# A change to a kernel

A Trainium2 kernel in raw Bass. Each change is traced through the code before it is run; then its result is given, and at the end why.

## The inputs

From the reference program:

~~~python
D_MODEL = 1024
BATCH = 1
SEQ = 512
DEPTH = 1
MEM_LEN = 256
ROPE_THETA = 500000.0
EPS = 1e-6
NEG = -1e30
Q_BLOCK = 128
N_BRANCH = 3
BRANCH_WIDTH = 512
A_HEADS = 8
A_HEAD_DIM = 64
A_ROT = A_HEAD_DIM // 4
IDX_HEADS = 8
IDX_DIM = 64
IDX_ROT = IDX_DIM // 4
TOPK_MAX = 256
B_HEADS = 8
B_NOPE = 64
B_ROPE = 32
B_VDIM = 64
B_QK = B_NOPE + B_ROPE
B_Q_RANK = 384
B_KV_RANK = 256
M_HEADS = 4
M_HEAD_DIM = 128
SPLITS = (
    A_HEADS * A_HEAD_DIM,
    A_HEADS * A_HEAD_DIM,
    A_HEADS * A_HEAD_DIM,
    IDX_HEADS * IDX_DIM,
    IDX_DIM,
    IDX_HEADS,
    BRANCH_WIDTH,
    B_Q_RANK,
    B_KV_RANK,
    B_ROPE,
    BRANCH_WIDTH,
    M_HEADS * M_HEAD_DIM,
    BRANCH_WIDTH,
    N_BRANCH * D_MODEL,
)
D_IN = (4 * A_HEADS * A_HEAD_DIM + IDX_DIM + IDX_HEADS + BRANCH_WIDTH
        + B_Q_RANK + B_KV_RANK + B_ROPE + BRANCH_WIDTH
        + M_HEADS * M_HEAD_DIM + BRANCH_WIDTH + N_BRANCH * D_MODEL)
POOL_WINDOWS = (2, 4, 8, 16)
N_HEADS = 16
def setup_inputs(seed=0):
    out = dict(first_inputs(seed))
    for name, value in second_inputs(seed + 1).items():
        if name != "x":
            out[name + "_2"] = value
    return out
def setup_inputs(seed=0):
    import zlib
    import numpy as np
    out = dict(_drawn_inputs(seed))
    spreads = {}
    factors = {'g_norm': 8.0,
     'g_qn_a': 8.0,
     'g_kn_a': 8.0,
     'g_cq': 8.0,
     'g_ckv': 8.0,
     'g_qn_b': 8.0,
     'g_kn_b': 8.0,
     'g_mem': 8.0,
     'g_qn_m': 8.0,
     'g_kn_m': 8.0,
     'pe_k_2': 64.0,
     'pe_v_2': 30.28,
     'norm_mix_2': 8.0,
     'w_in_2': 5.917,
     'w_pool_2': 6.052,
     'pool_scale_2': 8.0,
     'w_ck1_2': 8.0,
     'w_ck2_2': 8.0,
     'w_cv1_2': 8.0,
     'w_cv2_2': 8.0,
     'w_proj_pool_2': 6.054,
     'w_proj_nsa_2': 8.0,
     'w_out_2': 5.795,
     'norm_mlp_2': 64.0,
     'w_ff1_2': 8.0,
     'w_ff2_2': 8.0}
    for name, (base, spread) in spreads.items():
        noise = np.random.default_rng([zlib.crc32(name.encode()), seed]).standard_normal(out[name].shape)
        drawn = base * np.exp(spread * noise) if base else spread * noise
        out[name] = __import__('jax').numpy.asarray(drawn.astype(out[name].dtype))
    for name, factor in factors.items():
        out[name] = (out[name] * factor).astype(out[name].dtype)
    return out
~~~

## The kernel

This version passes the check below. Parts that the changes do not touch are left out, as marked.

~~~python
from contextlib import ExitStack
import numpy as np
import concourse.bass as bass
from concourse import mybir
ALU = mybir.AluOpType
ACT = mybir.ActivationFunctionType
AX = mybir.AxisListType
F32 = mybir.dt.float32
F32R = mybir.dt.float32r
I32 = mybir.dt.int32
P = 128
S = 512
TT = S // P
D = 1024
KT = D // P
NEG = -1e30
TAKEN = -3e38
BIG = 3e38
EPS = 1e-6
TOPK = 128
TWO_PI = 2 * np.pi
ROUND = 1.5 * 2.0 ** 23
PI_LOW = 3.1415925
QA, KA, VA, QI, KI, WI, ZA, CQ, CKV, KR, ZB, QM, ZM, GATES = (
    0, 512, 1024, 1536, 2048, 2112, 2120, 2632, 3016, 3272, 3304, 3816, 4328, 4840)
IN1_W = GATES // 10
KVB, QB, KB, YTA, YTB, YTM = 0, 1024, 1792, 2760, ZB, ZM
GATED, MERGED, XRES = 512, 1536, 3816
U2, Q2, KC2, VC2, KS2, VS2, KW2, VW2, GN2, GATES2 = (
    0, 512, 1536, 1664, 1792, 1920, 2048, 2176, 2304, 2352)
IN2_W = GATES2 // 6
W1C = 2352
POOLC, WPOOLC = 3376, 3648
GATED2 = 512
NCMP = 31
HEADS = 8
# ... lines 37 to 44 stand in the diff
CMP_SHIFT, CMP_EXP, CMP_SUM, CMP_NORM, CMP_T = (3, 24), (4, 25), (5, 26), (6, 27), (8, 40)
SCORE_BANKS = (0, 1, 6, 7)
PAIR_GATE0, PAIR_UQ, PAIR_UKV, PAIR_GATE1, PAIR_MERGE, PAIR_OUT1, PAIR_IN2, PAIR_M2, PAIR_OUT2, PAIR_FF = (
    48, 52, 54, 58, 54, 90, 98, 122, 150, 158)
RING = 4
IN1_AT, IN1_COL, MEM_AT = (0, 1, 2, 3, 4, 5, 8, 9, 10, 11), (3, 4, 0, 1, 2, 5, 6, 7, 8, 9), (6, 7)
STRIP_GATE0, STRIP_UQ, STRIP_UKV, STRIP_GATE1, STRIP_MERGE, STRIP_OUT1, STRIP_IN2, STRIP_M2, STRIP_OUT2, STRIP_FF = (
    12, 13, 14, 17, 16, 28, 30, 36, 44, 46)
STRIPS = ("A" * 12 + "D" + "AAAA" + "D" + "DD" + "DDDD" * 2 + "DD" + "A" * 6 + "D" * 8 + "DD"
          + "D" + "DDD" * 7 + "DD")
PAIRS_OF = [4] * 13 + [2, 1, 2, 1] + [4] + [2, 2] + [4, 4, 2, 2] * 2 + [4] * 8 + [4, 4, 2, 2, 4, 4, 4, 4] + [4, 4] + [4] + [4, 2, 2] * 7 + [2, 2]
GROUPS = {}
GROUP_OF = []
for _name, _n, _who in (
        ("vec", 1, "A"), ("vec2", 1, "A"), ("mem", 4, "AD"), ("iq", 4, "AD"), ("ik", 1, "AD"), ("r1", 1, "A"),
        ("aq", 4, "A"), ("ak", 4, "A"), ("cq", 3, "AD"), ("ckv", 2, "AD"),
        ("b0", 8, "A"), ("b1", 8, ("A", "D")), ("mq", 4, "A"), ("mk", 2, "A"),
        ("ck", 1, "D"), ("cv", 1, "D"), ("rb", 1, "A"),
        ("ckh", 1, "D"), ("cvh", 1, "D"), ("ckt", 1, "A"), ("cvt", 1, "A"),
        ("kcmp", 1, "D"), ("vcmp", 1, "D"), ("pd", 4, "A"), ("kct", 1, "A"), ("py", 4, "A"),
        ("n0", 6, "AD"), ("n1", 6, "AD"), ("end", 0, "")):
    GROUPS[_name] = len(GROUP_OF)
    GROUP_OF += [_who] * _n if isinstance(_who, str) else list(_who) * (_n // 2)
LOW_GROUPS = ("iq", "ik", "r1", "cq", "ckv", "rb", "ckt", "cvt", "kcmp", "vcmp", "py", "n0")
def group_bank(name, n):
    return (2 if name in LOW_GROUPS else 6) + (GROUPS[name] + n) % 2
def strip_banks(s):
    first = 4 * ((s + (s <= STRIP_GATE1)) % 2)
    return slice(first, first + 4)
def groups_emptied(who, through):
    return sum(who in g for g in GROUP_OF[:through + 1])
def strip_end(s):
    return sum(PAIRS_OF[:s + 1])
def strips_emptied(who, through):
    return sum(who == g for g in STRIPS[:through + 1])
def at(i, count):
    if isinstance(i, int):
        return count(i)
    step = count(2) - count(1)
    return i * step + (count(1) - step)
def wait(eng, sem, value):
    if not isinstance(value, int) or value > 0:
        eng.wait_ge(sem, value)
def constants():
    p = np.arange(P)
    out = {"ident": np.eye(P)}
    causal = np.zeros((P, S))
    causal[:, S - P:] = np.where(p[None, :] <= p[:, None], 0.0, NEG)
    out["causal"] = causal
    inva = 500000.0 ** (-np.arange(0, 16, 2) / 16)
    invb = 500000.0 ** (-np.arange(0, 32, 2) / 32)
    out["inv"] = np.tile(np.concatenate([inva, invb])[None], (P, 1))
    pos = (np.arange(TT)[None, :] * P + p[:, None]).astype(np.float64)
    inv2 = 10000.0 ** (-np.arange(0, 64, 2) / 64)
    ang = (pos[:, :, None].astype(np.float32) * inv2.astype(np.float32)).astype(np.float64)
    out["cos2"], out["sin2"] = np.cos(ang).reshape(P, -1), np.sin(ang).reshape(P, -1)
    end = p * 16 + 31
    angc = (end[:, None].astype(np.float32) * inv2.astype(np.float32)).astype(np.float64)
    out["cosc"], out["sinc"] = np.cos(angc), np.sin(angc)
    end = np.arange(NCMP) * 16 + 31
    cmask = np.full((P, TT, 32), NEG)
    cmask[:, :, :NCMP] = np.where(end[None, None, :] <= pos[:, :, None], 0.0, NEG)
    out["cmask"] = cmask.reshape(P, -1)
    out["anyc"] = (pos >= 31).astype(np.float64)
    first, rest, halo = (np.zeros((P, 4, n)) for n in (P, P, 16))
    for g, w in enumerate(WINDOWS):
        for t in range(P):
            lo = max(0, t - w + 1)
            first[lo:t + 1, g, t] += 1.0 / min(t + 1, w)
            rest[lo:t + 1, g, t] += 1.0 / w
            first[t, g, t] -= 1.0
# ... lines 116 to 121 left out
def two_block_kernel(
# ... lines 123 to 126 left out
    with ExitStack() as ctx:
# ... lines 128 to 231 left out
        sums = place("sums", [P, 8])
        rsum = place("rsum", [P, 8])
# ... lines 234 to 237 left out
        probs_c = proj[:, :, POOLC:POOLC + 256]
# ... lines 239 to 246 left out
        bank = [ctx.enter_context(nc.psum_tensor(f"bank{i}", [P, 512], F32)) for i in range(8)]
        VEC = dict(norm=0, mem=8, qb=16, kb=17, qa=18, ka=19, qm=20, km=21,
                   mix=22, mlp=30, pool=38, cq=42, ckv=45, pek=47, pev=63)
        names = (
# ... lines 251 to 257 left out
            "scores", "masked", "exps", "rsums", "normed", "probs_t", "copied_a", "copied_d", "applied", "o_emptied",
            "cmp_scores", "cmp_evicted", "cmp_turned", "cmp_taken", "cmp_shifted", "cmp_exp", "cmp_rsum", "cmp_normed", "cmp_t", "cmp_copied_a", "cmp_copied_d",
# ... lines 260 to 262 left out
        sem = {n: ctx.enter_context(nc.semaphore(n)) for n in names}
        landed = [ctx.enter_context(nc.semaphore(f"landed{i}")) for i in range(RING)]
        UNITS, PASSES = [], []
        STAGE_UNITS, STAGE_PASSES = {}, {}
        def add_pass(stage, units, **empty):
            STAGE_UNITS.setdefault(stage, [len(UNITS), 0])
            STAGE_PASSES.setdefault(stage, [len(PASSES), 0])
            for j, u in enumerate(units):
                UNITS.append(dict(dict(start=True, stop=True, gate=None, k_lo=None), **u,
                                  pas=len(PASSES), first=j == 0, last=j == len(units) - 1))
            PASSES.append(dict(last=len(UNITS) - 1, **empty))
            STAGE_UNITS[stage][1] = len(UNITS)
# ... lines 275 to 288 left out
        for pair in range(HEADS // 2):
            add_pass("a", [unit(h, i, q=q_t[half_rows(h), pair, i * P:(i + 1) * P],
                                k=k_t[half_rows(h), pair, 0:(i + 1) * P], mask=allow_mask(i), n=(i + 1) * P,
                                v=[proj[:, t, VA + 64 * h:VA + 64 * h + 64] for t in range(i + 1)], scale=64 ** -0.5)
                           for i in LARGE_SMALL for h in (2 * pair, 2 * pair + 1)],
# ... lines 294 to 306 left out
        def nsa_unit(g, pair, i, kind, odd):
            h = 2 * pair + odd
            u = dict(q=queries2[g][h][:, i * P:(i + 1) * P], scale=64 ** -0.5, start=i == LARGE_SMALL[0] and kind == 1, stop=kind == 2,
# ... lines 310 to 315 left out
        for g in range(2):
            for pair in range(HEADS // 2):
                add_pass("n", [nsa_unit(g, pair, i, kind, odd)
                               for large, small in (LARGE_SMALL[0:2], LARGE_SMALL[2:4])
                               for kind in (1, 2) for i in (large, small) for odd in range(2)],
                         z=None, y=proj[:, pair, Q2 + S * g:Q2 + S * g + S])
        def sc_slots(stage):
            if stage == "a":
                more = [proj[:, t, QA:QA + S] for t in range(4)]
            elif stage == "n":
# ... lines 326 to 329 left out
        def prob_slots(stage):
# ... lines 331 to 333 left out
            elif stage == "n":
# ... lines 335 to 341 left out
        ORDER["n"].insert(ORDER["n"].index(p_n + CMP_KEYS), "keys")
        ORDER["n"].insert(ORDER["n"].index(p_n + CMP_ROWS), "rows")
        def entry(stage, pos):
            order = ORDER[stage]
            return order[pos] if 0 <= pos < len(order) else None
        def is_step(e):
            return e is not None and e not in ("keys", "rows")
        def applied_at(stage, pos):
            if stage not in TOGETHER:
# ... lines 351 to 353 left out
            return [p for p in (entry(stage, q) for q in both) if is_step(p)]
        def turns_first(stage, pos):
            return stage in TOGETHER and pos % 2 == 0
# ... lines 357 to 367 left out
        def _(sp):
# ... lines 369 to 449 left out
            for j in range(6):
                c = (j + 3) % 6 * IN2_W
                for q in range(4):
# ... lines 453 to 459 left out
                    elif j == 2:
                        sp.dma_start(w1v[:, 4 * q:4 * q + 4, :],
                                     w_cv1_2[0, S * q:S * q + S, :].rearrange("(l p) c -> p l c", p=P)).then_inc(sem["w1v_in"], 16)
                    elif j == 3 and q == 0:
                        for k, w in enumerate((w_ck2_2, w_cv2_2)):
                            sp.dma_start(wc2[:, k], w[0].rearrange("(j p) c -> p j c", p=P)).then_inc(sem["wc2_in"], 16)
                    elif j == 3 and q == 1:
                        sp.dma_start(proj[:, 0:4, POOLC:POOLC + 272], pool_d).then_inc(sem["pool_in"], 16)
                    elif j == 3 and q == 2:
                        sp.dma_start(proj[:, 0:4, WPOOLC:WPOOLC + P], w_pool_2[0].rearrange("g c d -> c g d"))\
                          .then_inc(sem["wpool_in"], 16)
                    elif j == 4:
# ... lines 472 to 479 left out
            sp.wait_ge(sem["applied"], len(UNITS))
# ... lines 481 to 506 left out
        def _(pool):
# ... lines 508 to 530 left out
            def attention(stage):
                slots, SC = sc_slots(stage), SC_OF[stage]
                u0 = STAGE_UNITS[stage][0]
                for u in range(*STAGE_UNITS[stage]):
                    w = UNITS[u]
                    if stage == "n" and u - u0 in (2 * CMP_NORM[0], 2 * CMP_NORM[1]):
                        g = CMP_NORM.index((u - u0) // 2)
# ... lines 538 to 543 left out
                    v = slots[u % SC][:, 0:w["n"]]
                    pool.wait_ge(sem["rsums"], u // 2 + 1)
                    gate = 1.0 if w["gate"] is None else w["gate"]
                    pool.tensor_scalar(v, v, rsum[:, u % SC:u % SC + 1], gate, ALU.mult, ALU.mult)\
                        .then_inc(sem["normed"], 1)
# ... lines 549 to 593 left out
        def _(pe):
# ... lines 595 to 598 left out
            def group(name, n, work):
# ... lines 600 to 604 left out
                work(bank[group_bank(name, n)]).then_inc(sem["group_done"], 1)
            def enter_strips(name, passes):
# ... lines 607 to 609 left out
                wait(pe, sem["o_emptied"], passes)
# ... lines 611 to 629 left out
            def strip_products(s, p0, tiles, halves, kt0, x_parts, width, feature_major, first=True, last=True,
                               tok=TT, before=None):
                x_hi, x_lo = x_parts
                for q in range(tiles):
# ... lines 634 to 637 left out
                    for kk in range(n_half):
# ... lines 639 to 643 left out
                        for b in range(tok):
                            dst = bank[strip_banks(s)][b]
# ... lines 646 to 672 left out
            def turn_x(r, k):
# ... lines 674 to 677 left out
                transposes([(proj[:, t, XRES + P * k:XRES + P * k + P], P, P) for t in range(TT)])(bank[k if r else k % 4])\
# ... lines 679 to 685 left out
            def raw_parts(r):
                def before(kt):
# ... lines 688 to 697 left out
                    if r == 2 and kt == 7:
                        pe.wait_ge(sem["r_spread"], 2)
                        transposes([(r_cols[:, t, :], P, P) for t in range(TT)])(bank[4]).then_inc(sem["r_turned"], 1)
                return before
            def scores(u, b):
                w = UNITS[u]
                o = bank[b][:, 0:w["k"].shape[-1]]
# ... lines 705 to 708 left out
            def step_scores(stage, pos):
                p, banks = entry(stage, pos), score_banks(stage, pos)
# ... lines 711 to 744 left out
            def index_scores(part):
                def before(kt):
                    if kt == 2:
                        strip_left(2 + part)
                    if kt >= 2:
                        for n in (12 * part + 2 * kt - 4, 12 * part + 2 * kt - 3):
# ... lines 751 to 753 left out
                            o, q = bank[4 * (1 - part) + n % 4][:, 0:(i + 1) * P], q_parts[:, h, i * P:(i + 1) * P]
# ... lines 755 to 757 left out
            def turn_z(n, first):
                pe.wait_ge(sem["z_ready"], n + 1)
                wait(pe, sem["zt_emptied"], 4 * n)
                c = (ZA, ZB, ZM)[n]
                for k in range(4):
                    transposes([(proj[:, t, c + P * k:c + P * k + P], P, P) for t in range(TT)])(bank[first + k])\
# ... lines 764 to 816 left out
            def turn(u, src):
                n_all = UNITS[u]["n"]
                for t in range(-(-n_all // P)):
                    n = min(P, n_all - t * P)
                    ins = pe.transpose(bank[2 + u % 2][0:n, t * P:(t + 1) * P], src[:, t * P:t * P + n], ident)
                ins.then_inc(sem["probs_t"], 1)
            def apply_tile(u, t, src):
                w = UNITS[u]
                nt = len(w["v"])
                n = min(P, w["n"] - t * P)
                ins = pe.matmul(bank[4 + w["pas"] % 2][w["rows"], w["cols"]], w["v"][t], src[0:n, t * P:(t + 1) * P],
# ... lines 828 to 830 left out
            def compressed_keys(g, banks):
                for quad in range(2):
                    for j in range(4):
                        ins = pe.matmul(bank[banks[quad]][32 * j:32 * j + 32, :], kc_t[:, g, :],
                                        queries2[g][4 * quad + j].bitcast(F32), start=True, stop=True, skip_group_check=True)
                    ins.then_inc(sem["cmp_scores"], 1)
            def compressed_rows(g, banks):
                for quad in range(2):
                    pe.wait_ge(sem["cmp_evicted"], 2 * g + quad + 1)
                    transposes([(cmp_rows[:, quad, i * P:i * P + P], P, P) for i in range(TT)])(bank[banks[quad]])\
                        .then_inc(sem["cmp_turned"], 1)
            def turn_compressed(g, quad, first_pass):
# ... lines 843 to 845 left out
                else:
                    pe.wait_ge(sem["cmp_copied_a"], g + 1)
                for i in range(TT):
                    ins = pe.transpose(bank[4 + (first_pass + 1) % 2][:, i * P:(i + 1) * P],
                                       proj[:, i, KC2 + P * quad:KC2 + P * quad + P], ident)
                ins.then_inc(sem["cmp_t"], 1)
            def apply_compressed(g, k, pas):
                pe.wait_ge(sem["cmp_copied_a"], g + 1)
                pe.wait_ge(sem["cmp_copied_d"], g + 1)
                quad, half_ = k // 2, k % 2
                pe.matmul(bank[4 + pas % 2][:], v_c[:, 2 * g + half_, :], probs_c[:, :, P * quad:P * quad + P],
                          start=False, stop=False, skip_group_check=True)
            def turn_step(stage, pos):
                p, sc_of, SC = entry(stage, pos), sc_slots(stage), SC_OF[stage]
                if is_step(p):
                    wait_copied(pe, 2 * p - 2)
                    wait_copied(pe, 2 * p - 1)
                    for u in (2 * p, 2 * p + 1):
                        pe.wait_ge(sem["normed"], u + 1)
                        turn(u, sc_of[u % SC])
            def attention(stage):
                p0, p1 = pairs_in(stage)
                prob_of = prob_slots(stage)
                LAG_T = LAG_T_OF[stage]
                LAG_PV = LAG_T + 1
                nsa = stage == "n"
                entrance = {"a": (STRIP_GATE0, 3, 4, 1), "b0": (STRIP_GATE1, 2, 3, 2),
                            "n": (STRIP_M2 + 3, 3, 4, 3)}.get(stage, (0, -1, -1, 0))
                for pos in range(len(ORDER[stage]) + LAG_PV):
                    e, two_back = entry(stage, pos), entry(stage, pos - 2)
# ... lines 876 to 879 left out
                    if turns_first(stage, pos):
                        turn_step(stage, pos - LAG_T)
                    if e is not None and pos >= AHEAD[stage]:
                        if two_back == "keys":
                            pe.wait_ge(sem["cmp_evicted"], 4)
                        elif two_back == "rows":
                            pe.wait_ge(sem["cmp_taken"], 4)
                        elif two_back is not None:
                            wait(pe, sem["masked"], 2 * two_back + 2)
                        if e == "keys":
                            compressed_keys(1, score_banks(stage, pos))
                        elif e == "rows":
# ... lines 892 to 894 left out
                    if nsa and is_step(e):
                        for g in range(2):
                            if e - p0 - CMP_T[g] in (0, 1):
                                turn_compressed(g, e - p0 - CMP_T[g], UNITS[2 * p0]["pas"] + 4 * g)
                    if not turns_first(stage, pos):
                        turn_step(stage, pos - LAG_T)
                    for p in applied_at(stage, pos - LAG_PV):
# ... lines 902 to 904 left out
                        w = UNITS[one]
                        if w["first"] and w["pas"] >= 2:
                            pe.wait_ge(sem["o_emptied"], w["pas"] - 1)
                        p_one, p_two = prob_of[one % len(prob_of)], prob_of[two % len(prob_of)]
                        if nsa and UNITS[two]["last"]:
                            apply_compressed((p - p0) // PER_GROUP, (p - p0) // 8 % 4, w["pas"])
                        if w["rows"] != UNITS[two]["rows"]:
# ... lines 912 to 914 left out
                        else:
                            for t in range(len(w["v"])):
                                apply_tile(one, t, p_one)
                            for t in range(len(UNITS[two]["v"])):
# ... lines 919 to 1118 left out
            def last_strip(buf, s, p0):
# ... lines 1120 to 1123 left out
                for t in range(TT):
                    c = slice(t * P, t * P + P)
                    for kt in range(4):
                        slot = (p0 + kt // 2) % RING
                        wh, wl = w_hi[:, slot, kt % 2, :], w_lo[:, slot, kt % 2, :]
                        for j, (lhs, rhs) in enumerate(((h_hi[:, kt, c], wh), (h_hi[:, kt, c], wl), (h_lo[:, kt, c], wh))):
                            ins = pe.matmul(bank[4 * (s % 2) + t][:], lhs, rhs, start=kt == 0 and j == 0,
# ... lines 1131 to 1151 left out
        def _(act):
# ... lines 1153 to 1155 left out
            def part_hi(p, slot, halves, width):
                act.wait_ge(landed[slot], p // RING * 16 + 16 if isinstance(p, int) else (p + (RING - slot)) * 4)
                act.activation(w_hi[:, slot, 0:halves, 0:width], raw[:, slot, 0:halves, 0:width], ACT.Copy)\
# ... lines 1159 to 1165 left out
            def group_wait(name, n):
                act.wait_ge(sem["group_done"], GROUPS[name] + n + 1)
                return bank[group_bank(name, n)]
            def strip_wait(i, s):
                act.wait_ge(sem["pair_used"], at(i, lambda j: strip_end(s(j))))
                sx = s(i if isinstance(i, int) else 1)
                return bank[strip_banks(sx)]
            def turned_hi(r, k, v, pair=None):
# ... lines 1174 to 1176 left out
                act.mul(xt_hi[:, k, :], bank[k if r else k % 4][:], vec[:, v + k:v + k + 1]).then_inc(sem["xt_hi"], 1)
            def row_squares(t, src, c, before):
                wait(act, sem["squares"], before)
# ... lines 1180 to 1200 left out
            def queries_hi(name, k, parts):
                b = group_wait(name, k)
                act.activation(parts[2 * k][0:64], b[0:64, :], ACT.Copy)
                act.activation(parts[2 * k + 1][64:128], b[64:128, :], ACT.Copy).then_inc(sem["group_a"], 1)
            def keys_hi(name, k, r, parts):
                b = group_wait(name, k)
                act.activation(parts[0][0:64], b[r, :], ACT.Copy)
                act.activation(parts[0][64:128], b[r, :], ACT.Copy).then_inc(sem["group_a"], 1)
            def index_relu(n0):
                for n in range(n0, n0 + 4):
# ... lines 1211 to 1214 left out
                    act.activation(sc[:, n % 4, 0:w], bank[(4 if n < 12 else 0) + n % 4][:, 0:w], ACT.Relu, scale=64 ** -0.5)\
# ... lines 1216 to 1220 left out
            def turned_z(n, c, first):
                act.wait_ge(sem["zt_done"], 4 * n + 4)
                for k in range(4):
                    act.mul(proj[:, k, c:c + S], bank[first + k][:], 0.5).then_inc(sem["zt_emptied"], 1)
# ... lines 1225 to 1245 left out
            act.activation(vec[:, 0:16], b[:, 0:16], ACT.Copy).then_inc(sem["group_a"], 1)
# ... lines 1247 to 1269 left out
            act.activation(vec[:, 16:79], b[:, 0:63], ACT.Copy).then_inc(sem["group_a"], 1)
# ... lines 1271 to 1286 left out
            act.activation(r_rows1[:], b[:], ACT.Copy).then_inc(sem["group_a"], 1)
# ... lines 1288 to 1315 left out
            act.activation(sq_km[:], kvm[:, :, 0:S], ACT.Square).then_inc(sem["sq_made"], 1)
            for p in range(31, 35):
                in1_hi(p)
            empty_mem(1)
            in1_hi(35)
            act.wait_ge(sem["emptied_a"], strips_emptied("A", IN1_AT[4]))
            head_squares()
            for p in range(36, 39):
                in1_hi(p)
            empty_in1(6)
            in1_hi(39)
            rank_squares()
            for p in range(40, 43):
                in1_hi(p)
            empty_in1(7)
            gate_tanh(1, ZB, 7)
            in1_hi(43)
            roots(0, stat, 64)
            for p in range(44, 47):
                in1_hi(p)
            act.wait_ge(sem["cq_squares"], 8)
            empty_in1(8)
            act.wait_ge(sem["emptied_a"], strips_emptied("A", IN1_AT[8]))
            act.activation(sq_m[:], proj[:, :, QM:QM + S], ACT.Square).then_inc(sem["sq_made"], 1)
            in1_hi(47)
            to_rows("q", 0, q_t)
            to_rows("q", 1, q_t)
            roots(1, stat2, 32)
            to_rows("q", 2, q_t)
            to_rows("q", 3, q_t)
            next_hi(PAIR_GATE0, S)
            to_rows("k", 0, k_t)
            to_rows("k", 1, k_t)
            next_hi(PAIR_GATE0 + 1, S)
            to_rows("k", 2, k_t)
            to_rows("k", 3, k_t)
            next_hi(PAIR_GATE0 + 2, S)
            turned_z(0, ZA, 4)
            empty_in1(9)
            next_hi(PAIR_GATE0 + 3, S)
            for k in range(2):
                ranks_hi("cq", k, cq_hi)
            ranks_hi("cq", 2, cq_hi)
            ranks_hi("ckv", 0, ckv_hi)
            part_hi(PAIR_UQ, PAIR_UQ % RING, 2, 384)
            gate_tanh(2, ZM, 9)
            ranks_hi("ckv", 1, ckv_hi)
            part_hi(PAIR_UQ + 1, (PAIR_UQ + 1) % RING, 1, 384)
            def attention(stage):
                p0, p1 = pairs_in(stage)
                sc_of, prob_of, SC = sc_slots(stage), prob_slots(stage), SC_OF[stage]
                LAG_T = LAG_T_OF[stage]
                nsa = stage == "n"
                def exps(u):
                    act.wait_ge(sem["masked"], u + 1)
                    v = sc_of[u % SC][:, 0:UNITS[u]["n"]]
                    act.activation(v, v, ACT.Exp, scale=-1.0, bias=negmax[:, u % SC:u % SC + 1],
                                   accum_out=sums[:, u % SC:u % SC + 1]).then_inc(sem["exps"], 1)
                def copy_turned(p):
                    if is_step(p):
                        u = 2 * p + 1
                        w = UNITS[u]
                        act.wait_ge(sem["probs_t"], u + 1)
                        wait(act, sem["applied"], u - len(prob_of) + 1)
                        n, r = (w["n"], P) if w["n"] >= P else (P, w["n"])
                        act.activation(prob_of[u % len(prob_of)][0:r, 0:n], bank[2 + u % 2][0:r, 0:n], ACT.Copy)\
                           .then_inc(sem["copied_a"], 1)
                for pos in range(len(ORDER[stage]) + LAG_T):
                    e, p = entry(stage, pos), entry(stage, pos - LAG_T)
                    if turns_first(stage, pos):
# ... lines 1386 to 1392 stand in the diff
                    if not is_step(e):
                        continue
                    exps(2 * e + 1)
# ... lines 1396 to 1406 stand in the diff
                            act.wait_ge(sem["o_emptied"], STAGE_PASSES["b1"][1])
                        act.activation(ys_a[0][:, t, :], proj[:, t, YTA:YTA + S], ACT.Copy).then_inc(sem["ysa_hi"], 1)
                    if nsa and e - p0 in (8, 12):
                        next_hi(PAIR_M2 + (14 if e - p0 == 8 else 15), S)
            def keep_compressed(g, banks):
                for quad in range(2):
                    act.wait_ge(sem["cmp_scores"], 2 * g + quad + 1)
                    act.mul(cmp_rows[:, quad, :], bank[banks[quad]][:], 64 ** -0.5).then_inc(sem["cmp_evicted"], 1)
            attention("a")
            yt = {"ya": proj[:, :, YTA:YTA + S], "yb": proj[:, :, YTB:YTB + S], "ym": proj[:, :, YTM:YTM + S]}
            def empty_uq(b):
                banks = strip_wait(0, lambda j: STRIP_UQ + 2 * b)
                for t in range(TT):
                    ins = act.activation(proj[:, t, QB + 384 * b:QB + 384 * b + 384], banks[t][:, 0:384], ACT.Copy)
                ins.then_inc(sem["emptied_a"], 1)
                act.wait_ge(sem["emptied_a"], strips_emptied("A", STRIP_UQ + 2 * b))
                act.activation(sq_q[:], proj[:, :, QB + 384 * b:QB + 384 * b + 384], ACT.Square).then_inc(sem["b_squares"], 1)
            def empty_ukv(b):
                banks = strip_wait(0, lambda j: STRIP_UKV + 2 * b)
                for t in range(TT):
                    ins = act.activation(proj[:, t, KVB + S * b:KVB + S * b + S], banks[t][:], ACT.Copy)
                ins.then_inc(sem["emptied_a"], 1)
                act.wait_ge(sem["emptied_a"], strips_emptied("A", STRIP_UKV + 2 * b))
                act.activation(sq_k[:].rearrange("p t (h d) -> p t h d", h=4),
                               proj[:, :, KVB + S * b:KVB + S * b + S].rearrange("p t (h d) -> p t h d", h=4)[:, :, :, 0:64],
                               ACT.Square).then_inc(sem["b_squares"], 1)
            def head_gain(r, h, who):
                b = group_wait(f"b{r}", 2 * h + (who == "k"))
                dst, g = (k_t, VEC["kb"]) if who == "k" else (q_t, VEC["qb"])
                act.mul(dst[0:96, h, :], b[0:96, :], vec[0:96, g:g + 1]).then_inc(sem["group_a"], 1)
            next_hi(PAIR_UKV, S)
            part_hi(PAIR_UQ + 3, (PAIR_UQ + 3) % RING, 2, 384)
            act.wait_ge(sem["o_emptied"], STAGE_PASSES["a"][1])
            act.activation(yt["ya"], proj[:, :, ZA:ZA + S], ACT.Copy).then_inc(sem["y_moved"], 1)
            empty_uq(0)
            part_hi(PAIR_UQ + 4, (PAIR_UQ + 4) % RING, 1, 384)
            next_hi(PAIR_UKV + 3, S)
            empty_ukv(0)
            next_hi(PAIR_GATE1, S)
            roots(2, stat, 32)
            empty_uq(1)
            next_hi(PAIR_GATE1 + 1, S)
            next_hi(PAIR_GATE1 + 2, S)
            empty_ukv(1)
            next_hi(PAIR_GATE1 + 3, S)
            turned_z(1, ZB, 4)
            roots(3, stat, 32)
            act.preload_act_table(ACT.Exp)
            for h in range(4):
                head_gain(0, h, "q")
                head_gain(0, h, "k")
                if h in (1, 3):
                    next_hi(PAIR_MERGE + 8 + h // 2, S)
            turned_z(2, ZM, 4)
            attention("b0")
            next_hi(PAIR_MERGE + 10, S)
            next_hi(PAIR_MERGE + 11, S)
            for h in range(4):
                head_gain(1, h, "q")
            attention("b1")
            for k in range(4):
                b = group_wait("mq", k)
                act.mul(q_t[:, k, :], b[:], vec[:, VEC["qm"]:VEC["qm"] + 1]).then_inc(sem["group_a"], 1)
            for k in range(2):
                b = group_wait("mk", k)
                act.mul(k_t[:, 2 * k:2 * k + 2, 0:256], b[:].rearrange("p (a n) -> p a n", a=2), vec[:, VEC["km"]:VEC["km"] + 1])\
                   .then_inc(sem["group_a"], 1)
            attention("m")
            def gated1(b):
                return proj[:, 2 * b:2 * b + 2, GATED:GATED + D]
# ... lines 1477 to 1484 left out
            for n, name in enumerate(("ya", "yb", "ym")):
                if n:
                    act.activation(ys[n % 2][0][:], yt[name], ACT.Copy).then_inc(sem["ys_hi"], 1)
# ... lines 1488 to 1544 left out
            def mean_out(g):
                b = group_wait("pd", g)
                act.activation(d_t[:, g, :], b[:], ACT.Copy).then_inc(sem["group_a"], 1)
# ... lines 1548 to 1568 left out
            act.activation(r_rows[:], b[:], ACT.Copy).then_inc(sem["group_a"], 1)
# ... lines 1570 to 1594 left out
            for g in range(2):
                for r in (slice(0, 64), slice(64, 128)):
                    ins = act.activation(kc_t[r, g, :], b[64 * g:64 * g + 64, 0:32], ACT.Copy)
# ... lines 1598 to 1608 left out
            act.activation(pool_parts[0], proj[:, :, U2:U2 + S], ACT.Copy).then_inc(sem["ys_hi"], 1)
# ... lines 1610 to 1630 left out
            for half_ in range(2):
                ins = act.activation(yn_hi[:, 4 * half_:4 * half_ + 4, :], yn[:, :, S * half_:S * half_ + S], ACT.Copy)
# ... lines 1633 to 1657 left out
            act.activation(r_rows[:], bank[4][:], ACT.Copy).then_inc(sem["r_kept"], 1)
# ... lines 1659 to 1678 left out
        def _(dve):
# ... lines 1680 to 1684 left out
            def group_wait(name, n):
                dve.wait_ge(sem["group_done"], GROUPS[name] + n + 1)
                return bank[group_bank(name, n)]
            def strip_wait(i, s):
                dve.wait_ge(sem["pair_used"], at(i, lambda j: strip_end(s(j))))
                sx = s(i if isinstance(i, int) else 1)
                return bank[strip_banks(sx)]
# ... lines 1692 to 1702 left out
            def over_rms(k, src, n):
                dve.wait_ge(sem["root_made"], k + 1)
                r, m, z = rstd[:, 0:n], src[:, 0:n], newton[:, 0:n]
                step(dve.reciprocal(r, r))
# ... lines 1707 to 1717 left out
            def turned_lo(r, k, v):
                dve.wait_ge(sem["xt_hi"], 8 * r + k + 1)
                dve.scalar_tensor_tensor(xt_lo[:, k, :], bank[k if r else k % 4][:], vec[:, v + k:v + k + 1],
# ... lines 1721 to 1817 left out
            keys_lo("ik", 0, half_rows(0), index_keys)
            index = {1: allow[:, 0:256], 2: allow[:, 256:640], 3: allow[:, 640:1152]}
            for n, (i, h) in enumerate((i, h) for i in range(1, TT) for h in range(HEADS)):
                dve.wait_ge(sem["ix_relu"], n + 1)
                if h:
                    dve.wait_ge(sem["ix_acc"], n)
                w = (i + 1) * P
                dve.scalar_tensor_tensor(index[i], sc[:, n % 4, 0:w], wi8[:, i, h:h + 1],
                                         causal_mask(i) if h == 0 else index[i], ALU.mult, ALU.add)\
                   .then_inc(sem["ix_acc"], 1)
            dve.wait_ge(sem["ix_acc"], 24)
            for r in range(TOPK // 8):
                for i in range(1, TT):
                    step(dve.max(m8[:], index[i]))
                    step(dve.match_replace(index[i], m8[:], index[i], TAKEN))
            for i in range(1, TT):
                step(dve.tensor_scalar(index[i], index[i], 0.5 * TAKEN, NEG, ALU.is_gt, ALU.mult))
                step(dve.tensor_tensor(index[i], index[i], causal_mask(i), ALU.add))
            def silu(n):
                z = proj[:, :, (ZA, ZB, ZM)[n]:(ZA, ZB, ZM)[n] + S]
                dve.wait_ge(sem["z_tanh"], n + 1)
                dve.scalar_tensor_tensor(z, z_tanh[n][:], 1.0, z, ALU.add, ALU.mult)\
                   .then_inc(sem["z_ready"], 1)
            dve.wait_ge(sem["sq_made"], 2)
            head_sums(sq_a[:], 0, 16, stat)
            mean_of(stat, 0, 64, 64).then_inc(sem["mean_made"], 1)
            silu(0)
            head_sums(sq_km[:], 0, 4, stat2)
            in1_emptied(6)
            kr = proj[:, :, KR:KR + 32]
            s_ = junk[:, 0:P].rearrange("p (t n) -> p t n", t=TT)
            step(dve.tensor_tensor(s_, kr, kr, ALU.mult))
            step(dve.tensor_reduce(kr_sq[:], s_, AX.X, ALU.add))
            step(dve.tensor_tensor(kr, kr, rows["kb"][0][:].unsqueeze(1).to_broadcast([P, TT, 32]), ALU.mult))
            step(rotate_heads(KR, 1, 32, 0, 16, cosb, sinb, rot_scratch(64)))
            over_rms(0, stat, 64)
            head_scale(heads(QA, 16, 64), 16, 64, 0)
            for k, c in enumerate((QA, KA)):
                v = heads(c, 8, 64)
                rotate_gained(v[:, :, :, 0:8], v[:, :, :, 8:16],
                              [gained_a[:, 4 * k + j].unsqueeze(2).to_broadcast([P, TT, 8, 8]) for j in range(4)],
                              [z.rearrange("p (t h n) -> p t h n", t=TT, h=8) for z in rot_scratch(256)])
            dve.sem_inc(sem["qk_ready"], 1)
            silu(1)
            gain_angles(gained, rows["qb"][0], cosb, sinb)
            dve.wait_ge(sem["sq_made"], 3)
            dve.wait_ge(sem["cq_squares"], 8)
            head_sums(sq_m[:], 16, 4, stat2)
            mean_of(stat2, 0, 8, P)
            mean_of(stat2, 8, 4, 384)
            mean_of(stat2, 12, 4, 256)
            mean_of(stat2, 16, 16, P).then_inc(sem["mean_made"], 1)
            over_rms(1, stat2, 32)
            for n, (c, w) in enumerate(((CQ, 384), (CKV, 256))):
                v = proj[:, :, c:c + w]
                step(dve.tensor_tensor(v, v, rstd[:, 8 + 4 * n:12 + 4 * n].unsqueeze(2).to_broadcast([P, TT, w]), ALU.mult))
            dve.sem_inc(sem["cq_ready"], 1)
            head_scale(kvm[:, :, 0:512].rearrange("p t (h d) -> p t h d", h=4), 4, P, 0)
            head_scale(heads(QM, 4, P), 4, P, 16)
            def mask_step(stage, pos):
                p, sc_of, SC = entry(stage, pos), sc_slots(stage), SC_OF[stage]
                for u, b in zip((2 * p, 2 * p + 1), score_banks(stage, pos)):
                    w = UNITS[u]
                    dve.wait_ge(sem["scores"], u + 1)
                    wait(dve, sem["probs_t"], u - SC + 1)
                    dve.tensor_tensor_reduce(sc_of[u % SC][:, 0:w["n"]], bank[b][:, 0:w["n"]], w["mask"],
                                             -w["scale"], BIG, ALU.add, ALU.min, negmax[:, u % SC:u % SC + 1])\
                       .then_inc(sem["masked"], 1)
            def attention(stage):
                p0, p1 = pairs_in(stage)
                sc_of, prob_of, SC = sc_slots(stage), prob_slots(stage), SC_OF[stage]
# ... lines 1889 to 1894 stand in the diff
                        w = UNITS[u]
                        dve.wait_ge(sem["probs_t"], u + 1)
                        wait(dve, sem["applied"], u - len(prob_of) + 1)
                        n, r = (w["n"], P) if w["n"] >= P else (P, w["n"])
                        dve.tensor_copy(prob_of[u % len(prob_of)][0:r, 0:n], bank[2 + u % 2][0:r, 0:n])\
# ... lines 1900 to 1924 stand in the diff
                        dve.wait_ge(sem["ysa_hi"], t + 1)
                        dve.tensor_tensor(ys_a[1][:, t, :], proj[:, t, YTA:YTA + S], ys_a[0][:, t, :].bitcast(F32), ALU.subtract)\
                           .then_inc(sem["ysa_lo"], 1)
                    if nsa and is_step(e):
                        for g in range(2):
                            if e - p0 == CMP_SHIFT[g]:
                                shift_compressed(g)
                            if e - p0 == CMP_SUM[g]:
                                sum_compressed(g)
                            if e - p0 == CMP_T[g] + 1:
                                dve.wait_ge(sem["cmp_t"], 2 * g + 2)
                                o = bank[4 + (UNITS[2 * p0]["pas"] + 4 * g + 1) % 2][:].rearrange("p (t n) -> p t n", t=TT)
                                dve.tensor_copy(probs_c[:, :, P:2 * P], o).then_inc(sem["cmp_copied_d"], 1)
                    p = entry(stage, pos - LAG_EMPTY)
                    if is_step(p) and UNITS[2 * p + 1]["last"]:
                        empty(UNITS[2 * p + 1]["pas"])
            def take_compressed(g, banks):
                mask = col["cmask"].rearrange("p (t n) -> p t n", t=TT).unsqueeze(2).to_broadcast([P, TT, 4, 32])
                for quad in range(2):
                    dve.wait_ge(sem["cmp_turned"], 2 * g + quad + 1)
                    dve.tensor_tensor(sc_c[:, :, 4 * quad:4 * quad + 4],
                                      bank[banks[quad]][:].rearrange("p (t h n) -> p t h n", t=TT, h=4),
                                      mask, ALU.add).then_inc(sem["cmp_taken"], 1)
            def shift_compressed(g):
                dve.wait_ge(sem["cmp_taken"], 2 * g + 2)
                step(dve.tensor_reduce(cmax[:], sc_c, AX.X, ALU.max))
                dve.tensor_tensor(sc_c, sc_c, cmax[:].unsqueeze(3).to_broadcast([P, TT, HEADS, 32]), ALU.subtract)\
                   .then_inc(sem["cmp_shifted"], 1)
            def sum_compressed(g):
                dve.wait_ge(sem["cmp_exp"], g + 1)
                step(dve.tensor_reduce(csum[:], sc_c, AX.X, ALU.add))
                step(dve.reciprocal(csum[:], csum[:]))
                dve.tensor_tensor(csum[:], csum[:], gsig[:, :, 24 * g:24 * g + 24:3], ALU.mult).then_inc(sem["cmp_rsum"], 1)
            def empty(q):
                w = PASSES[q]
                dve.wait_ge(sem["applied"], w["last"] + 1)
                o = bank[4 + q % 2][:]
                if w["z"] is None:
                    dve.tensor_copy(w["y"], o).then_inc(sem["o_emptied"], 1)
                else:
                    dve.tensor_tensor(w["y"], o, w["z"], ALU.mult).then_inc(sem["o_emptied"], 1)
            for name, parts, v, n in (("cq", (cq_hi, cq_lo), "cq", 3), ("ckv", (ckv_hi, ckv_lo), "ckv", 2)):
                for k in range(n):
                    b = group_wait(name, k)
                    dve.wait_ge(sem["group_a"], groups_emptied("A", GROUPS[name] + k))
                    dve.scalar_tensor_tensor(parts[1][:, k, :], b[:], vec[:, VEC[v] + k:VEC[v] + k + 1],
                                             parts[0][:, k, :].bitcast(F32), ALU.mult, ALU.subtract)\
                       .then_inc(sem["group_d"], 1)
            silu(2)
            def scale_gates1(s, g, first_half=False):
                banks = strip_wait(0, lambda j: s)
                for m in (2, 3, 0, 1):
                    ins = dve.tensor_tensor(g(m), banks[m][:], r_rows1[:], ALU.mult)
                    if m == 3 and first_half:
                        ins.then_inc(sem["gate_half"], 1)
                ins.then_inc(sem["emptied_d"], 1)
            dve.wait_ge(sem["group_a"], groups_emptied("A", GROUPS["r1"]))
            for k in range(2):
                mask_step("a", k)
            attention("a")
            for r in range(2):
                dve.wait_ge(sem["b_squares"], 2 * r + 1)
                head_sums(sq_q[:], 0, 4, stat)
                dve.wait_ge(sem["b_squares"], 2 * r + 2)
                head_sums(sq_k[:], 16, 4, stat)
                k_stat = stat[:, 16:32].rearrange("p (t h) -> p t h", t=TT)
                step(dve.tensor_tensor(k_stat, k_stat, kr_sq[:].unsqueeze(2).to_broadcast([P, TT, 4]), ALU.add))
                mean_of(stat, 0, 32, 96).then_inc(sem["mean_made"], 1)
                over_rms(2 + r, stat, 32)
                qb, kb = heads(QB + 384 * r, 4, 96), heads(KB + 384 * r, 4, 96)
# ... lines 1995 to 2186 left out
            def hidden(i, parity, s, f):
                banks = strip_wait(i, s)
                wait(dve, sem["h_hi"], at(i, f))
                wait(dve, sem["h_lo"], at(i, f))
# ... lines 2191 to 2218 left out
            for t in range(TT):
                dve.wait_ge(sem["tile_done"], t + 1)
                v = proj[:, t, XRES + S:XRES + 2 * S]
                dve.tensor_tensor(v, v, bank[4 * ((STRIP_FF + 23) % 2) + t][:], ALU.add).then_inc(sem["x_added"], 1)
# ... lines 2223 to 2245 left out
~~~

## The check

Each version is built for the chip and then run in the instruction-level simulator with its race detector on. The run must end, and the outputs must be finite and agree with the reference within bounds. A version can fail by a data race, a semaphore race, a deadlock, NaN or inf, wrong values, a read of memory that it has not written, or a refusal by the build. The simulator fills memory that was never written with NaN and refuses most reads of bytes that still belong to an earlier tile. The race detector takes semaphore waits and drains, with what follows from them, as order. Queue order serves between TensorE's matmuls and transposes, except in the row-tile case below; on another engine it does not order a compute instruction's write after an earlier compute instruction's read, whatever the distance. It also counts as data races, when nothing orders them, two engines on one PSUM bank and 32-partition quadrant, reads included; two matmuls from different row tiles of one tiling mode into one bank and quadrant; and two Pool instructions in which different Q7 cores both read or both write the same 16 partitions, the cores being counted from each operand's start partition. A wait on an engine's compute instruction covers its earlier compute instructions. Most reads of SBUF or PSUM bytes last written under another tensor's name are refused, padding included.

## Change 1, to the kernel above

~~~diff
--- before.py
+++ after.py
@@ -37,8 +37,8 @@
 WINDOWS = (2, 4, 8, 16)
 SC_OF = {"a": 8, "n": 8, "b0": 6, "b1": 6, "m": 6}
 LAG_T_OF = {"a": 3, "n": 3, "b0": 2, "b1": 2, "m": 2}
+LARGE_SMALL = (3, 0, 2, 1)
 TOGETHER = "an"
-LARGE_SMALL = (3, 0, 2, 1)
 PER_GROUP = 32
 AHEAD = {"a": 2, "b0": 2, "b1": 0, "m": 0, "n": 2}
 CMP_KEYS, CMP_ROWS = 22, 23
@@ -1386,7 +1386,14 @@
                         copy_turned(p)
                     if is_step(e):
                         exps(2 * e)
-                    if not turns_first(stage, pos):
+                    if nsa and is_step(e) and e - p0 in CMP_T:
+                        g = CMP_T.index(e - p0)
+                        act.wait_ge(sem["cmp_t"], 2 * g + 1)
+                        o = bank[4 + (UNITS[2 * p0]["pas"] + 4 * g + 1) % 2][:].rearrange("p (t n) -> p t n", t=TT)
+                        act.activation(probs_c[:, :, 0:P], o, ACT.Copy).then_inc(sem["cmp_copied_a"], 1)
+                    if turns_first(stage, pos):
+                        copy_turned(entry(stage, pos + 1 - LAG_T))
+                    elif stage not in TOGETHER:
                         copy_turned(p)
                     if e == "keys":
                         keep_compressed(1, score_banks(stage, pos))
@@ -1396,11 +1403,6 @@
                     if nsa and e - p0 in CMP_EXP:
                         act.wait_ge(sem["cmp_shifted"], CMP_EXP.index(e - p0) + 1)
                         act.activation(sc_c, sc_c, ACT.Exp).then_inc(sem["cmp_exp"], 1)
-                    if nsa and e - p0 in CMP_T:
-                        g = CMP_T.index(e - p0)
-                        act.wait_ge(sem["cmp_t"], 2 * g + 1)
-                        o = bank[4 + (UNITS[2 * p0]["pas"] + 4 * g + 1) % 2][:].rearrange("p (t n) -> p t n", t=TT)
-                        act.activation(probs_c[:, :, 0:P], o, ACT.Copy).then_inc(sem["cmp_copied_a"], 1)
                     if stage == "m" and e - p0 in (3, 4, 5, 6):
                         t = e - p0 - 3
                         if t == 0:
@@ -1889,6 +1891,12 @@
                 LAG_T = LAG_T_OF[stage]
                 LAG_EMPTY = LAG_T + 2
                 nsa = stage == "n"
+                def sums_inverse(p):
+                    if is_step(p):
+                        c = 2 * p % SC
+                        dve.wait_ge(sem["exps"], 2 * p + 2)
+                        wait(dve, sem["normed"], 2 * p + 2 - SC)
+                        dve.reciprocal(rsum[:, c:c + 2], sums[:, c:c + 2]).then_inc(sem["rsums"], 1)
                 def copy_turned(p):
                     if is_step(p):
                         u = 2 * p
@@ -1900,25 +1908,23 @@
                            .then_inc(sem["copied_d"], 1)
                 for pos in range(len(ORDER[stage]) + LAG_EMPTY):
                     e = entry(stage, pos)
+                    if pos == AHEAD[stage]:
+                        sums_inverse(entry(stage, pos - 1))
                     if pos == AHEAD[stage] and stage == "a":
                         scale_gates1(STRIP_GATE0, lambda m: mix2[:, m, :], first_half=True)
                     if pos == AHEAD[stage] and stage == "b0":
                         scale_gates1(STRIP_GATE1, lambda m: mix2[:, 4 + m, :], first_half=True)
                     if pos == AHEAD[stage] and nsa:
                         weigh(STRIP_M2 + 3, True, None, None, first_half=True)
-                    if turns_first(stage, pos):
+                    if stage in TOGETHER:
                         copy_turned(entry(stage, pos - LAG_T))
                     if e == "rows":
                         take_compressed(1, score_banks(stage, pos))
                     if is_step(e) and pos >= AHEAD[stage]:
                         mask_step(stage, pos)
-                    p = entry(stage, pos - 1)
-                    if is_step(p):
-                        c = 2 * p % SC
-                        dve.wait_ge(sem["exps"], 2 * p + 2)
-                        wait(dve, sem["normed"], 2 * p + 2 - SC)
-                        dve.reciprocal(rsum[:, c:c + 2], sums[:, c:c + 2]).then_inc(sem["rsums"], 1)
-                    if not turns_first(stage, pos):
+                    if pos != AHEAD[stage]:
+                        sums_inverse(entry(stage, pos - 1))
+                    if stage not in TOGETHER:
                         copy_turned(entry(stage, pos - LAG_T))
                     if stage == "m" and is_step(e) and e - p0 in (4, 5, 6, 7):
                         t = e - p0 - 4
~~~

### Trace

1. The diff in order.
 - `LARGE_SMALL` moves above `TOGETHER`; same value.
 - Act `attention`: the `CMP_T` copy (reads bank 4 or 5, writes `probs_c[:, :, 0:P]`, increments `cmp_copied_a`) moves from after `exps(2 * e + 1)` to just after `exps(2 * e)`.
 - Act `attention`: in stages "a" and "n" an even position now also copies `entry(stage, pos + 1 - LAG_T)`; odd positions copy nothing. It touches bank 3, `prob_of`, `probs_t`, `applied`, `copied_a`.
 - DVE: `sums_inverse` wraps the reciprocal (`exps`, `normed`, `rsums`, `sums`, `rsum`). At `pos == AHEAD` it runs before `scale_gates1` or `weigh`.
 - DVE: in "a" and "n" `copy_turned` (bank 2, `copied_d`) always precedes `mask_step`; previously at odd positions it came after the reciprocal.

2. Name order. `LARGE_SMALL` is read only by later code, and `TOGETHER` does not use it. No effect.

3. Is every pair copied once by Act? LAG_T is 3. Even pos 2k copies entries 2k-3 (the line before `exps(2 * e)`) and 2k-2. Stage "a" has 4 passes of 8 units, so 16 entries and positions 0..18. Pos 0: entries -3, -2, none. Pos 2: -1, 0. Pos 8: 5, 6. Pos 16: 13, 14. Pos 18: 15, 16 (none). Each of 0..15 appears once, ascending, so `copied_a` counts as before. Stage "n" has 64 pairs plus "keys" and "rows": positions 0..68, with 63 and 64 at 66, 65 at 68. `is_step` drops the None and string entries.

4. Can the early copy deadlock? Act at 2k now waits, between `exps(2 * e)` and `exps(2 * e + 1)`, for `probs_t` of entry 2k-2. PE turns that entry at pos 2k+1, after `step_scores`. Take k=4, plain steps: Act pos 8 waits for turn(6) at PE pos 9. PE pos 9 first needs `masked` for entry 7, which DVE gives at its pos 7. DVE pos 7 needs copy(4), hence turn(4) at PE pos 7, and before it the reciprocal of 5 at DVE pos 6, which needs `exps` of entry 5 from Act pos 5. Turn(6) itself needs `normed` of 6: reciprocal at DVE pos 7, `exps` from Act pos 6. It also needs both copies of 5: Act pos 8's first copy and DVE pos 8's copy. None of these needs `exps` of unit 17, the item now held back.

5. The DVE side of that loop. DVE pos 9 now does copy(6) before mask(9). Turn(6) on PE pos 9 precedes any need of mask(9), since `two_back` at PE pos 9 is entry 7. DVE then waits in `sums_inverse` for `exps` of entry 8, which Act gives after copy(6). Act's copy(6) does not wait on DVE's copy(6). The chain advances.

6. Is the `applied` wait a trap? `wait(act, sem["applied"], u - len(prob_of) + 1)` has a slot count in left-out lines. PE's turn(2k-1) at pos 2k+2 must wait for the copies of 2k-2 by `wait_copied`, so those applications must be reachable before that point in either version. Up to there PE requires masks through entry 2k and normalised entries through 2k-1. It does not require `exps` of the second unit of 2k or of anything at 2k+1. Holding those back adds no cycle.

7. First trip and entrance. Act pos 2: `exps(4)` waits for mask of pair 2, which DVE issues after its gates; then copy(0) waits for turn(0) at PE pos 3. The entrance lines are left out; the tuple names positions 3 and 4, and DVE's strip work with `gate_half` and `emptied_d` all lies in its pos 2, ahead of mask(2). DVE pos 2 itself now waits first for `exps` of pair 1. Its masks were issued ahead for "a" (`for k in range(2): mask_step("a", k)`), and Act pos 1 copies nothing. For "b0" Act has LAG_T 2, so positions 0 and 1 copy nothing either. That wait ends before the gates are needed.

8. For b1 and m, AHEAD is 0: `sums_inverse(entry(stage, -1))` gets None. Every later position takes the `pos != AHEAD` branch. In "a", "b0", "n" pos 2 takes the first branch and skips the second. So each reciprocal occurs once, in order, and `rsums` still matches Pool's `u // 2 + 1`.

9. The compressed branch, g=0. Pair 8 is at pos 8. PE pos 8: scores, then `turn_compressed(0, 0)`, giving `cmp_t` 1. PE pos 9: scores, `turn_compressed(0, 1)`, which waits `cmp_copied_a` 1, and only then turn(6). Would copy(6) before the `CMP_T` copy lock Act? It would, but the moved block sits ahead of `copy_turned(entry(stage, pos + 1 - LAG_T))`: `cmp_copied_a` is given first. DVE pos 9 copies 6, masks 9, inverts 8, then reads `cmp_t` 2. No cycle.

10. "keys" and "rows". With the pairs in ascending order, keys sit at 22, pair 22 at 23, rows at 24, pair 23 at 25; the initial order is in left-out lines. Act pos 22 now copies entry 20 before `keep_compressed`. Turn of 20 is at PE pos 23, after scores of pair 22, which need only `masked` of entry 21. `cmp_evicted` is first needed at PE pos 24. Adjacent positions 22 and 23 would have cycled; pair 22 lies between, so this closes. At pos 24 Act copies 21; entry 22 is "keys" and is skipped. DVE pos 24 copies 21, then takes the rows, fed by PE pos 24.

11. Group g=1: pair 40 lies at pos 42, even again, so step 9 repeats with `cmp_t` 3 and `cmp_copied_a` 2. Exp at pair 25 (pos 27, odd) has no copies near it; sum at pair 26 waits for it from pos 28. At g=0 exp is on pos 4 after copy(2), whose turn at PE pos 5 needs mask(3), issued before `shift_compressed(0)`.

12. Races. Bank 3: PE rewrites it after `wait_copied`, Act reads after `probs_t`. Bank 2 likewise with DVE. `prob_of` writes keep the `applied` wait. For `probs_c` at g=1, `cmp_t` 3 comes after pass 3's applications on PE; the Trainium skill's PSUM page says matmuls start and complete in program order, so that wait covers those reads. The Act read of bank 5 stays between `cmp_t` and the `cmp_copied_a` wait in `turn_compressed` and `apply_compressed`.

13. `sums` and `rsum`: the reciprocal keeps `exps` and `normed` waits. Act's rewrite of `sums` eight units on follows `masked`, whose `probs_t` wait leads back through `normed` and `rsums` to the reciprocal. `negmax` has the same chain. Moving copies about `mask_step` changes none of it. Operands are the same shapes as before.

14. Weighing: no fault was met. The riskiest new wait is Act's copy of entry 2k-2 inside position 2k, above all at pair 8; it closes because the `cmp_copied_a` copy stands ahead of it and PE pos 2k+1 needs only older masks. What remains is left-out entrance, order and slot lines. The forecast is a pass.

Verdict before the run: it passes the check (chance of passing: 87 in 100).

### Result

The version passed the check. It also gave the right result on a Trainium2 chip.

## Why change 1 passed

A near version deadlocked:

~~~text
DeadlockException: Deadlock detected!
simulate(): machine quiescent with 25 timeline(s) still parked — deadlock:
  core 0 I-10518: parked on SemWait { wait: SyncWait { sync_type: semaphore, id: 173, ant_name: Some("probs_t"), wait_mode: sem_ge_imm, wait_value: Some(94), wait_reg: None }, receive_overhead_ns: 4 }
  core 0 I-1139: parked on SemWait { wait: SyncWait { sync_type: semaphore, id: 171, ant_name: Some("rsums"), wait_mode: sem_ge_imm, wait_value: Some(49), wait_reg: None }, receive_overhead_ns: 35 }
[cut]
~~~

From that version to this one:

~~~diff
--- before.py
+++ after.py
@@ -1387,4 +1387,9 @@
                     if is_step(e):
                         exps(2 * e)
+                    if nsa and is_step(e) and e - p0 in CMP_T:
+                        g = CMP_T.index(e - p0)
+                        act.wait_ge(sem["cmp_t"], 2 * g + 1)
+                        o = bank[4 + (UNITS[2 * p0]["pas"] + 4 * g + 1) % 2][:].rearrange("p (t n) -> p t n", t=TT)
+                        act.activation(probs_c[:, :, 0:P], o, ACT.Copy).then_inc(sem["cmp_copied_a"], 1)
                     if turns_first(stage, pos):
                         copy_turned(entry(stage, pos + 1 - LAG_T))
@@ -1399,9 +1404,4 @@
                         act.wait_ge(sem["cmp_shifted"], CMP_EXP.index(e - p0) + 1)
                         act.activation(sc_c, sc_c, ACT.Exp).then_inc(sem["cmp_exp"], 1)
-                    if nsa and e - p0 in CMP_T:
-                        g = CMP_T.index(e - p0)
-                        act.wait_ge(sem["cmp_t"], 2 * g + 1)
-                        o = bank[4 + (UNITS[2 * p0]["pas"] + 4 * g + 1) % 2][:].rearrange("p (t n) -> p t n", t=TT)
-                        act.activation(probs_c[:, :, 0:P], o, ACT.Copy).then_inc(sem["cmp_copied_a"], 1)
                     if stage == "m" and e - p0 in (3, 4, 5, 6):
                         t = e - p0 - 3
~~~

The place most easily broken is Act at `e - p0` = 8. `copy_turned(entry(stage, pos + 1 - LAG_T))` now makes Act wait for the turn of entry 6, which PE issues at pos 9. At that position PE first runs `turn_compressed` for quad 1, whose printed branch holds `pe.wait_ge(sem["cmp_copied_a"], g + 1)`. The `CMP_T` copy that raises `cmp_copied_a` now stands before the added copy, so PE gets its increment and turns entry 6.

In the near version that copy came after `exps(2 * e + 1)`, behind the added wait: Act waited for PE and PE for Act. The message fits. `probs_t` 94 is Act's `u + 1` with u = 93, pair 46. `rsums` 49 is Pool's `u // 2 + 1` for pair 48, whose second `exps` lay behind that wait. The pairs differ by two, as entries 6 and 8 do, so `p0` is likely 40. The instruction ids name no engine, so this pairing is likely; PE's own wait is likely in the cut part.

In the older passing kernel the late copy was safe because Act at pos 8 waited only for entry 5, turned at PE pos 8. The rule comes from the code: an increment must not stand behind a wait that it feeds.

The trace in hindsight. Step 9 decided it: it found that a copy of entry 6 ahead of the `CMP_T` copy would lock Act, and named the order that prevents it; the near run ended in that deadlock. Step 6's "PE requires masks through entry 2k" holds only indirectly: position 2k+2 is even, so `turn_step` comes before that position's `masked` wait, and PE's own `masked` waits reach only entry 2k-1. The mask of 2k is needed because turn(2k-1) waits for `normed`, and past `AHEAD` DVE masks 2k before it inverts the sums of 2k-1. The conclusion there is unharmed.

Step 9 took the condition of the `else` branch from left-out lines. Steps 7 and 10 rested on the unprinted entrance and initial order, step 6 on the slot count, and step 12's "bank 5" on an unprinted pass number. The pass settles the doubts about deadlock at the entrance, keys and rows in the simulator. The chip run gave the right result.

To carry over. When a wait is moved earlier in one engine's loop, list every increment which that engine issues after it, and check whether the engine it waits for needs one of them first, at the special positions as well as the ordinary ones.
